# A change to a kernel

A Trainium2 kernel in Tile. Each change is traced through the code before it is run; then its result is given, and at the end why.

## The inputs

From the reference program:

~~~python
D_MODEL = 2048
BATCH = 1
SEQ = 256
DEPTH = 1
N_META = 16
CHUNK = 64
MIX_WIDTH = D_MODEL
GLA_WIDTH = MIX_WIDTH // 2
POOL_WIDTH = MIX_WIDTH - GLA_WIDTH
GLA_HEADS = 4
GLA_DV = GLA_WIDTH // GLA_HEADS
GLA_DK = GLA_DV // 2
GLA_KW = GLA_HEADS * GLA_DK
GATE_RANK = 16
GATE_TAU = 16.0
POOL_WINDOWS = (2, 4, 8, 16)
POOL_GROUPS = len(POOL_WINDOWS)
POOL_GC = POOL_WIDTH // POOL_GROUPS
D_FF = 4 * D_MODEL
EPS = 1e-6
SPLIT_POINTS = (
    GLA_KW,
    2 * GLA_KW,
    2 * GLA_KW + GLA_WIDTH,
    2 * GLA_KW + 2 * GLA_WIDTH,
    2 * GLA_KW + 2 * GLA_WIDTH + GATE_RANK,
)
D_IN = 2 * GLA_KW + 2 * GLA_WIDTH + GATE_RANK + POOL_WIDTH
kernel_name = "hybrid_gla_multiscale_pool_meta"
_drawn_inputs = setup_inputs
def setup_inputs(seed: int = 0) -> dict:
    key = jax.random.key(seed)
    ks = jax.random.split(key, 16)
    f32 = jnp.float32
    nrm = lambda k, shape, s: jax.random.normal(k, shape, f32) * s
    return {
        "x": nrm(ks[0], (BATCH, SEQ, D_MODEL), 1.0),
        "meta_tokens": nrm(ks[1], (N_META, D_MODEL), 1.0),
        "norm1_w": 1.0 + nrm(ks[2], (DEPTH, D_MODEL), 0.02),
        "w_in": nrm(ks[3], (DEPTH, D_MODEL, D_IN), D_MODEL ** -0.5),
        "gate_w2": nrm(ks[4], (DEPTH, GATE_RANK, GLA_KW), GATE_RANK ** -0.5),
        "gate_b": nrm(ks[5], (DEPTH, GLA_KW), 0.1),
        "gla_norm_w": 1.0 + nrm(ks[6], (DEPTH, GLA_DV), 0.02),
        "pool_w": nrm(ks[7], (DEPTH, POOL_GROUPS, POOL_GC, POOL_GC), POOL_GC ** -0.5),
        "pool_scale": 1.0 + nrm(ks[8], (DEPTH, POOL_WIDTH), 0.1),
        "w_out": nrm(ks[9], (DEPTH, MIX_WIDTH, D_MODEL), MIX_WIDTH ** -0.5),
        "norm2_w": 1.0 + nrm(ks[10], (DEPTH, D_MODEL), 0.02),
        "mlp_w1": nrm(ks[11], (DEPTH, D_MODEL, D_FF), D_MODEL ** -0.5),
        "mlp_w2": nrm(ks[12], (DEPTH, D_FF, D_MODEL), D_FF ** -0.5),
        "final_norm_w": 1.0 + nrm(ks[13], (D_MODEL,), 0.02),
    }
def setup_inputs(seed=0):
    import zlib
    import numpy as np
    out = dict(_drawn_inputs(seed))
    spreads = {}
    factors = {'norm1_w': 3.012,
     'gate_b': 3.486,
     'gla_norm_w': 20.308,
     'norm2_w': 10.806,
     'final_norm_w': 21.343,
     'pool_scale': 3.202}
    for name, (base, spread) in spreads.items():
        noise = np.random.default_rng([zlib.crc32(name.encode()), seed]).standard_normal(out[name].shape)
        drawn = base * np.exp(spread * noise) if base else spread * noise
        out[name] = __import__('jax').numpy.asarray(drawn.astype(out[name].dtype))
    for name, factor in factors.items():
        out[name] = (out[name] * factor).astype(out[name].dtype)
    return out
~~~

## The kernel

This version passes the check below.

~~~python
from contextlib import ExitStack
import concourse.bass as bass
import concourse.tile as tile
from concourse import mybir
from concourse._compat import with_exitstack
F32 = mybir.dt.float32
F32R = mybir.dt.float32r
I32 = mybir.dt.int32
AF = mybir.ActivationFunctionType
ALU = mybir.AluOpType
PSUM = bass.MemoryType.PSUM
P = 128
D = 2048
KD = D // P
S = 256
NT = S // P
META = 16
L = META + S
H = 4
DK = 128
DV = 256
RANK = 16
FF = 4 * D
GROUPS = 8
EPS = 1e-6
MAGIC = 0x5F3759DF
C_TRI, C_AFH, C_AFT, C_AFM, C_ID, C_ONE, C_MASK = 0, 128, 192, 320, 336, 464, 592
N_TRI, N_CONST = 336, 720
@with_exitstack
def hybrid_gla_pool_kernel(
    ctx: ExitStack,
    tc: tile.TileContext,
    wts: bass.AP,
    xT: bass.AP,
    x: bass.AP,
    meta: bass.AP,
    w_glr: bass.AP,
    gate_w2: bass.AP,
    rows: bass.AP,
    cols: bass.AP,
    pool_w: bass.AP,
    const: bass.AP,
    out: bass.AP,
):
    nc = tc.nc
    act, dve, pe = nc.scalar, nc.vector, nc.tensor
    cp = ctx.enter_context(tc.tile_pool(name="cp", bufs=1))
    big = ctx.enter_context(tc.tile_pool(name="big", bufs=1))
    mp = ctx.enter_context(tc.tile_pool(name="mp", bufs=4))
    rawp = ctx.enter_context(tc.tile_pool(name="rawp", bufs=3))
    hip = ctx.enter_context(tc.tile_pool(name="hip", bufs=4))
    lop = ctx.enter_context(tc.tile_pool(name="lop", bufs=4))
    accp = ctx.enter_context(tc.tile_pool(name="accp", bufs=4, space=PSUM))
    gpp = ctx.enter_context(tc.tile_pool(name="gpp", bufs=4, space=PSUM))
    gt = ctx.enter_context(tc.tile_pool(name="gt", bufs=4))
    gstack = ctx.enter_context(ExitStack())
    gq = gstack.enter_context(tc.tile_pool(name="gq", bufs=1))
    def acc():
        return accp.tile([P, 512], F32, tag="acc", name="acc")
    def gp():
        return gpp.tile([P, 512], F32, tag="gp", name="gp")
    def split(raw, hi, lo):
        act.copy(out=hi, in_=raw)
        dve.tensor_tensor(out=lo, in0=raw, in1=hi.bitcast(F32), op=ALU.subtract)
    side = []
    def idle():
        pass
    def run_side(n=1):
        for _ in range(min(n, len(side))):
            side.pop(0)()
    def raw_chunk(ci, parts=1):
        raw = rawp.tile([P, 2048], F32, tag="raw", name="raw")
        n = 2048 // parts
        for i in range(parts):
            nc.sync.dma_start(out=raw[:, i * n : (i + 1) * n], in_=wts[ci, :, i * n : (i + 1) * n])
        return raw
    def halves(raw):
        res = []
        for hf in range(2):
            hi = hip.tile([P, 1024], F32R, tag="hi", name="hi")
            lo = lop.tile([P, 1024], F32R, tag="lo", name="lo")
            split(raw[:, hf * 1024 : (hf + 1) * 1024], hi, lo)
            res.append((hi, lo))
        return res
    cst = cp.tile([P, N_CONST], F32, name="cst")
    ident = cst[:, C_ID : C_ID + P]
    col = cp.tile([P, 24], F32, name="col")
    n2, psc = col[:, 0:16], col[:, 16:24]
    one = cp.tile([P, 1], F32, name="one")
    dve.memset(one, 1.0)
    warm = cp.tile([P, 512], mybir.dt.bfloat16, name="warm")
    dve.memset(warm, 1.0)
    ps = gp()
    for _ in range(9):
        pe.matmul(ps, warm[:, :P], warm, start=True, stop=True)
    warm = cp.tile([P, 1], F32, name="warm1")
    act.activation(warm, one, AF.Exp)
    u_hi = big.tile([P, KD, L], F32R, tag="u_hi", name="u_hi")
    u_lo = big.tile([P, KD, L], F32R, tag="u_lo", name="u_lo")
    def load_x(k0, n):
        st = mp.tile([P, 4, L + 1], F32, tag="m", name="xTs")
        nc.sync.dma_start(out=st[:, :n], in_=xT[:, k0 : k0 + n, :])
        return st
    def make_u(k, st):
        w = st[:, L : L + 1]
        act.activation(u_hi[:, k, :], st[:, :L], AF.Copy, scale=w)
        dve.scalar_tensor_tensor(
            out=u_lo[:, k, :], in0=st[:, :L], scalar=w,
            in1=u_hi[:, k, :].bitcast(F32), op0=ALU.mult, op1=ALU.subtract,
        )
    early = gq.tile([P, 768], F32, tag="gw0", name="early")
    glr_raw, gb = early[:, 512:], early[:, :512]
    g2 = gq.tile([48, 512], F32, tag="gw1", name="g2")
    gnw = gq.tile([P, DV], F32, name="gnw")
    def rsqrt(dst, ssq, n, parts, w):
        v = cp.tile([P, w], F32, tag="rs_v", name="rs_v", bufs=2)[:parts]
        a = cp.tile([P, w], F32, tag="rs_a", name="rs_a", bufs=2)[:parts]
        dve.tensor_scalar(out=v, in0=ssq, scalar1=1.0 / n, scalar2=EPS, op0=ALU.mult, op1=ALU.add)
        dve.tensor_scalar(
            out=dst.bitcast(I32), in0=v.bitcast(I32), scalar1=-0.5, scalar2=float(MAGIC),
            op0=ALU.mult, op1=ALU.add,
        )
        for _ in range(3):
            dve.tensor_tensor(out=a, in0=v, in1=dst, op=ALU.mult)
            dve.scalar_tensor_tensor(out=a, in0=a, scalar=-0.5, in1=dst, op0=ALU.mult, op1=ALU.mult)
            dve.scalar_tensor_tensor(out=dst, in0=a, scalar=1.5, in1=dst, op0=ALU.add, op1=ALU.mult)
    ssq1 = cp.tile([P, 3], F32, name="ssq1")
    dve.memset(ssq1, 1.0)
    rstd = cp.tile([P, 3], F32, name="rstd")
    rbc = cp.tile([P, L], F32, name="rbc")
    def rms1():
        for t in range(3):
            n = P if t < 2 else META
            xn = mp.tile([P, D], F32, tag="m", name="xn")
            nc.sync.dma_start(out=xn[:n], in_=x[:, t, :] if t < 2 else meta)
            act.activation(xn[:n], xn[:n], AF.Square, accum_out=ssq1[:n, t : t + 1])
    def rms1_end():
        rsqrt(rstd, ssq1, D, P, 3)
    def rms1_rows():
        ps = gp()
        for t in range(3):
            n = P if t < 2 else META
            o = META + t * P if t < 2 else 0
            dg = gt.tile([P, P], F32, tag="sm", name="dg")
            dve.tensor_scalar(
                out=dg[:n, :n], in0=ident[:n, :n], scalar1=rstd[:n, t : t + 1], scalar2=None, op0=ALU.mult
            )
            pe.matmul(ps[:, o : o + n], cst[:n, C_ONE : C_ONE + P], dg[:n, :n], start=True, stop=True)
        dve.tensor_copy(out=rbc, in_=ps[:, :L])
    def ws_strip(raws, lo_t, side=None):
        n = L - lo_t
        ps = [acc(), acc()]
        for c, raw in enumerate(raws):
            if callable(raw):
                raw = raw()
            for hf, (hi, lo) in enumerate(halves(raw)):
                for j in range(4):
                    k = c * 8 + hf * 4 + j
                    for m in range(2):
                        o = ps[m][:, :n]
                        cs = slice(j * 256 + m * P, j * 256 + (m + 1) * P)
                        pe.matmul(o, hi[:, cs], u_hi[:, k, lo_t:L], start=k == 0, stop=False)
                        pe.matmul(o, hi[:, cs], u_lo[:, k, lo_t:L], start=False, stop=False)
                        pe.matmul(o, lo[:, cs], u_hi[:, k, lo_t:L], start=False, stop=k == KD - 1)
                run_side()
        return [p[:, :n] for p in ps]
    def as_chunk(ps, ci, a_hi, a_lo, off, ks, k0, first, last):
        hs = halves(raw_chunk(ci))
        for j in range(4):
            hi, lo = hs[j // 2]
            cs = slice((j % 2) * 512, (j % 2 + 1) * 512)
            k = k0 + j
            for t in range(NT):
                ts = slice(off + t * P, off + (t + 1) * P)
                st, sp = first and j == 0, last and j == 3
                pe.matmul(ps[t], a_hi[:, k, ts], hi[:, cs], start=st, stop=False)
                pe.matmul(ps[t], a_hi[:, k, ts], lo[:, cs], start=False, stop=False)
                pe.matmul(ps[t], a_lo[:, k, ts], hi[:, cs], start=False, stop=sp)
            if j % 2:
                run_side()
    kp = [acc() for _ in range(H)]
    for c in range(4):
        raw = rawp.tile([P, 2048], F32, tag="raw", name="raw")
        xs = {}
        if c == 0:
            steps = ((0, 1), (1, 1), (2, 2))
        else:
            steps = ((0, 4),)
        for o, n in steps:
            st = load_x(4 * c + o, n)
            for j in range(n):
                xs[o + j] = st[:, j]
            nc.sync.dma_start(
                out=raw[:, o * 512 : (o + n) * 512], in_=wts[c, :, o * 512 : (o + n) * 512]
            )
        w = []
        for hf in range(2):
            hi = hip.tile([P, 1024], F32R, tag="hi", name="hi")
            lo = lop.tile([P, 1024], F32R, tag="lo", name="lo")
            for j in (2 * hf, 2 * hf + 1):
                make_u(4 * c + j, xs[j])
                cs = slice((j % 2) * 512, (j % 2 + 1) * 512)
                split(raw[:, j * 512 : (j + 1) * 512], hi[:, cs], lo[:, cs])
            w.append((hi, lo))
        for jj in ((0,), (1,), (2, 3)) if c == 0 else ((0, 1), (2, 3)) if c < 3 else ((0, 1, 2, 3),):
            for m in range(H):
                for j in jj:
                    k = 4 * c + j
                    hi, lo = w[j // 2]
                    o = kp[m][:, :L]
                    cs = slice((j % 2) * 512 + m * P, (j % 2) * 512 + (m + 1) * P)
                    pe.matmul(o, hi[:, cs], u_hi[:, k, :], start=k == 0, stop=False)
                    pe.matmul(o, hi[:, cs], u_lo[:, k, :], start=False, stop=False)
                    pe.matmul(o, lo[:, cs], u_hi[:, k, :], start=False, stop=k == KD - 1)
    ci = 4
    nc.sync.dma_start(out=glr_raw, in_=w_glr)
    nc.sync.dma_start(out=cst, in_=const)
    nc.sync.dma_start(out=col, in_=cols)
    nc.sync.dma_start(out=g2, in_=gate_w2)
    nc.sync.dma_start(out=gb, in_=rows[:, 0:512].partition_broadcast(P))
    nc.sync.dma_start(out=gnw, in_=rows[:, 512:768].partition_broadcast(P))
    kT = [gq.tile([P, L], F32, name=f"kT{h}") for h in range(H)]
    for m in range(H):
        if m % 2:
            dve.tensor_copy(out=kT[m], in_=kp[m][:, :L])
        else:
            act.copy(out=kT[m], in_=kp[m][:, :L])
    def norm_k():
        for m in range(H):
            dve.tensor_tensor(out=kT[m], in0=kT[m], in1=rbc, op=ALU.mult)
    def norm_k_late():
        rms1_rows()
        norm_k()
    cr = gq.tile([P, N_TRI], F32R, name="cr")
    act.copy(out=cr, in_=cst[:, :N_TRI])
    side += [rms1, idle, idle, rms1_end, idle, norm_k_late]
    def ws_next(lo_t=0):
        nonlocal ci
        a, b = ci, ci + 1
        ci += 2
        return ws_strip([lambda: raw_chunk(a), lambda: raw_chunk(b)], lo_t)
    gl = gq.tile([P, KD, 48], F32R, tag="vn2", name="gl")
    glr_v = glr_raw.rearrange("p (k c) -> p k c", c=RANK)
    dve.memset(gl.bitcast(F32), 0.0)
    act.copy(out=gl[:, :, 0:16], in_=glr_v)
    dve.tensor_tensor(
        out=gl[:, :, 32:48], in0=glr_v, in1=gl[:, :, 0:16].bitcast(F32), op=ALU.subtract
    )
    ps = acc()
    for k in range(KD):
        pe.matmul(ps[:48, :L], gl[:, k, :], u_hi[:, k, :], start=k == 0, stop=False)
        pe.matmul(ps[:48, :L], gl[:, k, :], u_lo[:, k, :], start=False, stop=k == KD - 1)
    glrT = gq.tile([48, L], F32, name="glrT")
    act.copy(out=glrT, in_=ps[:48, :L])
    lgs = []
    def log_gates():
        lg, l_hi, l_lo = (mp.tile([P, 3, 512], d, tag="m", name="lg") for d in (F32, F32R, F32R))
        lgs.extend((l_hi, l_lo))
        g = mp.tile([P, 3, 512], F32, tag="m", name="g")
        dve.memset(g[:, 2], 0.0)
        for t in (2, 0, 1):
            n = P if t < 2 else META
            o = META + t * P if t < 2 else 0
            ps = gp()
            pe.matmul(ps[:n], glrT[:, o : o + n], g2, start=True, stop=True)
            dve.scalar_tensor_tensor(
                out=g[:n, t], in0=ps[:n], scalar=rstd[:n, t : t + 1], in1=gb[:n], op0=ALU.mult, op1=ALU.add
            )
        act.activation(lg, g, AF.Abs)
        act.activation(lg, lg, AF.Exp, scale=-1.0)
        act.activation(lg, lg, AF.Ln, bias=1.0)
        dve.scalar_tensor_tensor(out=lg, in0=g, scalar=0.0, in1=lg, op0=ALU.min, op1=ALU.subtract)
        split(lg, l_hi, l_lo)
    eG = [gq.tile([P, S], F32, name=f"eG{h}") for h in range(H)]
    ki = [gq.tile([P, S], F32, name=f"ki{h}") for h in range(H)]
    ke = [gq.tile([P, L], F32, name=f"ke{h}") for h in range(H)]
    ken = [gq.tile([P, 2 * DK], F32, name=f"ken{h}") for h in range(H)]
    dtot = gq.tile([P, H], F32, name="dtot")
    def gates(h, t):
        hs = slice(h * DK, (h + 1) * DK)
        ps = gp()
        if t < 2:
            n = 320 if t == 0 else 192
            r = cr[:, C_TRI : C_TRI + n]
            for i in range(2):
                pe.matmul(ps[:, :n], lgs[i][:, t, hs], r, start=i == 0, stop=i == 1)
            ts = slice(t * P, (t + 1) * P)
            act.activation(eG[h][:, ts], ps[:, 0:128], AF.Exp)
            act.activation(ki[h][:, ts], ps[:, 0:128], AF.Exp, scale=-1.0)
            act.activation(ke[h][:, 144 + 64 * t : 208 + 64 * t], ps[:, 128:192], AF.Exp)
            if t == 0:
                act.activation(ke[h][:, 16:144], ps[:, 192:320], AF.Exp)
        else:
            r = cr[:META, C_AFM : C_AFM + META]
            for i in range(2):
                pe.matmul(ps[:, :META], lgs[i][:META, 2, hs], r, start=i == 0, stop=i == 1)
            act.activation(ke[h][:, :META], ps[:, :META], AF.Exp)
            dve.tensor_tensor(out=ki[h], in0=kT[h][:, META:], in1=ki[h], op=ALU.mult)
            dve.tensor_tensor(out=ke[h][:, :144], in0=kT[h][:, :144], in1=ke[h][:, :144], op=ALU.mult)
            kv = ke[h][:, 144:].rearrange("p (t c) -> p t c", t=2)
            dve.tensor_tensor(
                out=kv, in0=kT[h][:, META:].rearrange("p (t c) -> p t c", t=2)[:, :, :64], in1=kv, op=ALU.mult
            )
            dve.tensor_tensor(
                out=dtot[:, h : h + 1], in0=eG[h][:, 63:64], in1=eG[h][:, 127:128], op=ALU.mult
            )
    def k_natural(h):
        ps = gp()
        pe.transpose(ps[:, :P], ke[h][:, META : META + P], ident)
        pe.transpose(ps[:META, P : 2 * P], ke[h][:, :META], ident)
        act.copy(out=ken[h][:, :P], in_=ps[:, :P])
        act.copy(out=ken[h][:META, P : 2 * P], in_=ps[:META, P : 2 * P])
    side += [log_gates, idle, idle]
    for h in range(H):
        for t in range(3):
            side.append(lambda h=h, t=t: gates(h, t))
    for h in range(H):
        side.append(lambda h=h: k_natural(h))
    vn = [gq.tile([P if t < 2 else META, H * DV], F32, tag=f"vn{t}", name=f"vn{t}") for t in range(3)]
    def values(i, p):
        vT = gt.tile([P, 544], F32, tag="tmp", name="vT")
        for m in range(2):
            dve.tensor_copy(out=vT[:, m * L : (m + 1) * L], in_=p[m])
        def back():
            for t in range(3):
                n = P if t < 2 else META
                o = META + t * P if t < 2 else 0
                ps = gp()
                for m in range(2):
                    pe.transpose(ps[:n, m * P : (m + 1) * P], vT[:, m * L + o : m * L + o + n], ident)
                act.activation(
                    vn[t][:, i * 256 : (i + 1) * 256], ps[:n, :256], AF.Copy, scale=rstd[:n, t : t + 1]
                )
        side.insert(0, back)
    for i in range(4):
        values(i, ws_next())
    qd = [gq.tile([P, S], F32, name=f"qd{h}") for h in range(H)]
    qi = [gq.tile([P, S], F32, name=f"qi{h}") for h in range(H)]
    st = mp.tile([P, H, 2, DV], F32, tag="m", name="st")
    sc = [gq.tile([P, S], F32, name=f"sc{h}") for h in range(H)]
    gw = [gq.tile([P, H * DV], F32, tag=f"gw{t}", name=f"gw{t}") for t in range(2)]
    ssqo = cp.tile([P, 2 * H], F32, name="ssqo")
    rso = cp.tile([P, 2 * H], F32, name="rso")
    def evac_q(h, p):
        dve.tensor_tensor(out=qd[h], in0=p, in1=rbc[:, META:], op=ALU.mult)
        dve.scalar_tensor_tensor(
            out=qd[h], in0=qd[h], scalar=float(DK) ** -0.5, in1=eG[h], op0=ALU.mult, op1=ALU.mult
        )
        qv, iv = (q[h].rearrange("p (t c) -> p t c", t=2) for q in (qd, qi))
        act.copy(out=iv[:, :, :64], in_=qv[:, :, :64])
        for t in range(2):
            dve.tensor_scalar(
                out=iv[:, t, 64:], in0=qv[:, t, 64:], scalar1=eG[h][:, t * P + 63 : t * P + 64],
                scalar2=None, op0=ALU.mult,
            )
    def states(h):
        vs = slice(h * DV, (h + 1) * DV)
        ps = gp()
        pe.matmul(ps[:, :DV], ken[h][:META, P : 2 * P], vn[2][:, vs], start=True, stop=True)
        act.copy(out=st[:, h, 0], in_=ps[:, :DV])
        ps = gp()
        pe.matmul(ps[:, :DV], ken[h][:, :P], vn[0][:, vs], start=True, stop=True)
        dve.scalar_tensor_tensor(
            out=st[:, h, 1], in0=st[:, h, 0], scalar=dtot[:, h : h + 1],
            in1=ps[:, :DV], op0=ALU.mult, op1=ALU.add,
        )
    def scores(h):
        ps = gp()
        dve.memset(sc[h], 0.0)
        for t in range(2):
            ts = slice(t * P, (t + 1) * P)
            pe.matmul(ps[:, ts], ki[h][:, ts], qd[h][:, ts], start=True, stop=True)
            pe.matmul(
                ps[:64, 256 + 64 * t : 320 + 64 * t], ke[h][:, 144 + 64 * t : 208 + 64 * t],
                qd[h][:, t * P + 64 : (t + 1) * P], start=True, stop=True,
            )
        for t in range(2):
            ts = slice(t * P, (t + 1) * P)
            dve.copy_predicated(
                out=sc[h][:, ts], mask=cst[:, C_MASK : C_MASK + P].bitcast(I32), data=ps[:, ts]
            )
        act.copy(
            out=sc[h][:64].rearrange("p (t c) -> p t c", t=2)[:, :, 64:],
            in_=ps[:64, 256:384].rearrange("p (t c) -> p t c", t=2),
        )
    def output(h, t):
        vs = slice(h * DV, (h + 1) * DV)
        ts = slice(t * P, (t + 1) * P)
        ps = gp()
        pe.matmul(ps[:, :DV], qi[h][:, ts], st[:, h, t], start=True, stop=False)
        pe.matmul(ps[:, :DV], sc[h][:, ts], vn[t][:, vs], start=False, stop=True)
        i = t * H + h
        junk = gt.tile([P, 544], F32, tag="tmp", name="junk")[:, :DV]
        act.activation(junk, ps[:, :DV], AF.Square, accum_out=ssqo[:, i : i + 1])
        dve.tensor_tensor(out=gw[t][:, vs], in0=ps[:, :DV], in1=gw[t][:, vs], op=ALU.mult)
    def evac_r(s, ps):
        for t in range(2):
            g = gw[t][:, s * 512 : (s + 1) * 512]
            act.activation(g, ps[t], AF.Silu, scale=rstd[:, t : t + 1])
            for h in range(2):
                dve.tensor_tensor(
                    out=g[:, h * DV : (h + 1) * DV], in0=g[:, h * DV : (h + 1) * DV], in1=gnw, op=ALU.mult
                )
    for i in range(2):
        p = ws_next(META)
        for m in range(2):
            evac_q(2 * i + m, p[m])
            side.append(lambda h=2 * i + m: states(h))
            side.append(lambda h=2 * i + m: scores(h))
    def evac_hl(hi, lo, ps):
        act.copy(out=hi, in_=ps)
        dve.tensor_tensor(out=lo, in0=ps, in1=hi.bitcast(F32), op=ALU.subtract)
    for s in range(2):
        rp = [acc(), acc()]
        for c in range(4):
            as_chunk(rp, ci, u_hi, u_lo, META, 4, 4 * c, c == 0, c == 3)
            ci += 1
        evac_r(s, rp)
        for h in (2 * s, 2 * s + 1):
            for t in range(2):
                side.append(lambda h=h, t=t: output(h, t))
    mg = []
    def gla_norm(t):
        rsqrt(rso[:, t * H : (t + 1) * H], ssqo[:, t * H : (t + 1) * H], DV, P, H)
        for h in range(H):
            vs = slice(h * DV, (h + 1) * DV)
            dve.tensor_scalar(
                out=gw[t][:, vs], in0=gw[t][:, vs], scalar1=rso[:, t * H + h : t * H + h + 1],
                scalar2=None, op0=ALU.mult,
            )
    def gla_T(t, b):
        if not mg:
            mg.append(mp.tile([P, 8, S], F32R, tag="m", name="mg_hi"))
            mg.append(mp.tile([P, 8, S], F32R, tag="m", name="mg_lo"))
        ps = gp()
        for j in range(4):
            k = b * 4 + j
            pe.transpose(ps[:, j * P : (j + 1) * P], gw[t][:, k * P : (k + 1) * P], ident)
        pv = ps.rearrange("p (j c) -> p j c", c=P)
        ts = slice(t * P, (t + 1) * P)
        evac_hl(mg[0][:, 4 * b : 4 * b + 4, ts], mg[1][:, 4 * b : 4 * b + 4, ts], pv)
    for t in range(2):
        side.append(lambda t=t: gla_norm(t))
        for b in range(2):
            side.append(lambda t=t, b=b: gla_T(t, b))
    mo = []
    def pooling(g, p):
        pu = gt.tile([P, 2, L], F32, tag="tmp", name="pu")
        for m in range(2):
            dve.tensor_tensor(out=pu[:, m], in0=p[m], in1=rbc, op=ALU.mult)
        pw = gt.tile([P, 2, 256], F32, tag="pw", name="pw", bufs=2)
        nc.sync.dma_start(out=pw, in_=pool_w[:, g])
        def rest():
            cur, lo = pu, 0
            for i in range(g + 1):
                w = 1 << i
                nxt = gt.tile([P, 2, L], F32, tag="tmp", name="win")
                lo += w
                dve.tensor_tensor(
                    out=nxt[:, :, lo:], in0=cur[:, :, lo:], in1=cur[:, :, lo - w : L - w], op=ALU.add
                )
                cur = nxt
            y = gt.tile([P, 2, L], F32, tag="tmp", name="y")[:, :, META:]
            dve.scalar_tensor_tensor(
                out=y, in0=cur[:, :, META:], scalar=1.0 / (2 << g), in1=pu[:, :, META:],
                op0=ALU.mult, op1=ALU.subtract,
            )
            wh = gt.tile([P, 4, 256], F32R, tag="wh", name="wh", bufs=1)
            wl = gt.tile([P, 4, 256], F32R, tag="wl", name="wl", bufs=1)
            split(pw, wh[:, :2], wl[:, :2])
            split(y, wh[:, 2:], wl[:, 2:])
            if not mo:
                mo.append(mp.tile([P, 8, S], F32R, tag="m", name="mo_hi"))
                mo.append(mp.tile([P, 8, S], F32R, tag="m", name="mo_lo"))
            for m in range(2):
                ps = gp()
                for k in range(2):
                    ms = slice(m * P, (m + 1) * P)
                    pe.matmul(ps[:, :S], wh[:, k, ms], wh[:, 2 + k], start=k == 0, stop=False)
                    pe.matmul(ps[:, :S], wh[:, k, ms], wl[:, 2 + k], start=False, stop=False)
                    pe.matmul(ps[:, :S], wl[:, k, ms], wh[:, 2 + k], start=False, stop=k == 1)
                c = 2 * g + m
                act.activation(mo[0][:, c], ps[:, :S], AF.Copy, scale=psc[:, c : c + 1])
                dve.scalar_tensor_tensor(
                    out=mo[1][:, c], in0=ps[:, :S], scalar=psc[:, c : c + 1],
                    in1=mo[0][:, c].bitcast(F32), op0=ALU.mult, op1=ALU.subtract,
                )
        return rest
    for g in range(4):
        p = ws_next()
        if g == 3:
            while side:
                side.pop(0)()
        side.append(pooling(g, p))
    gstack.close()
    lp = ctx.enter_context(tc.tile_pool(name="lp", bufs=1))
    zt = ctx.enter_context(tc.tile_pool(name="zt", bufs=3))
    h = lp.tile([P, NT, D], F32, name="h")
    for t in range(NT):
        nc.sync.dma_start(out=h[:, t, :], in_=x[:, t, :])
    fw = lp.tile([P, D], F32, name="fw")
    nc.gpsimd.dma_start(out=fw, in_=rows[:, 768 : 768 + D].partition_broadcast(P))
    dve.tensor_scalar(out=fw, in0=fw, scalar1=-1.0 / 8192.0, scalar2=None, op0=ALU.mult)
    ssq2 = cp.tile([P, NT, 4], F32, name="ssq2")
    rs2 = cp.tile([P, NT], F32, name="rs2")
    tot = cp.tile([P, NT], F32, name="tot")
    ssq3 = cp.tile([P, NT, 5], F32, name="ssq3")
    rs3 = cp.tile([P, NT], F32, name="rs3")
    u2_hi = big.tile([P, KD, S], F32R, tag="u_hi", name="u2_hi")
    u2_lo = big.tile([P, KD, S], F32R, tag="u_lo", name="u2_lo")
    def add_h(p, t, a, b, ssq=None):
        hs = h[:, t, a:b]
        dve.tensor_tensor(out=hs, in0=p, in1=hs, op=ALU.add)
        if ssq is not None:
            junk = zt.tile([P, 512], F32, tag="r", name="junk2")[:, : b - a]
            act.activation(junk, hs, AF.Square, accum_out=ssq)
    def turn4(src):
        ps = gp()
        for j in range(4):
            pe.transpose(ps[:, j * P : (j + 1) * P], src[:, j * P : (j + 1) * P], ident)
        return ps
    def make_u2(s, t):
        ps = turn4(h[:, t, s * 512 : (s + 1) * 512])
        ts = slice(t * P, (t + 1) * P)
        for j in range(4):
            k = 4 * s + j
            pj = ps[:, j * P : (j + 1) * P]
            act.activation(u2_hi[:, k, ts], pj, AF.Copy, scale=n2[:, k : k + 1])
            dve.scalar_tensor_tensor(
                out=u2_lo[:, k, ts], in0=pj, scalar=n2[:, k : k + 1],
                in1=u2_hi[:, k, ts].bitcast(F32), op0=ALU.mult, op1=ALU.subtract,
            )
    wo = {}
    for src, s in (("g", 0), ("g", 1), ("o", 0), ("o", 1), ("g", 2), ("o", 2), ("g", 3), ("o", 3)):
        if src == "g":
            wo[s] = [acc(), acc()]
        a = mg if src == "g" else mo
        for c in range(2):
            as_chunk(wo[s], ci, a[0], a[1], 0, 4, 4 * c, src == "g" and c == 0, src == "o" and c == 1)
            ci += 1
        if src == "o":
            for t in range(NT):
                add_h(wo[s][t], t, s * 512, (s + 1) * 512, ssq2[:, t, s : s + 1])
            for t in range(NT):
                side.append(lambda s=s, t=t: make_u2(s, t))
    for t in range(NT):
        dve.tensor_reduce(out=tot[:, t : t + 1], in_=ssq2[:, t, :], axis=mybir.AxisListType.X, op=ALU.add)
    rsqrt(rs2, tot, D, P, NT)
    dve.tensor_tensor(out=rs2, in0=rs2, in1=rs2, op=ALU.mult)
    rz = {}
    def mlp1(g):
        nonlocal ci
        z_hi = mp.tile([P, 8, S], F32R, tag="m", name="z_hi")
        z_lo = mp.tile([P, 8, S], F32R, tag="m", name="z_lo")
        rz[g] = (z_hi, z_lo)
        for s in range(2):
            ps = [acc(), acc()]
            for c in range(4):
                as_chunk(ps, ci, u2_hi, u2_lo, 0, 4, 4 * c, c == 0, c == 3)
                ci += 1
            for t in range(NT):
                r = zt.tile([P, 512], F32, tag="r", name="r")
                act.activation(r, ps[t], AF.Relu, scale=rs2[:, t : t + 1])
                q = zt.tile([P, 512], F32, tag="q", name="q")
                dve.scalar_tensor_tensor(
                    out=q, in0=ps[t], scalar=0.0, in1=r, op0=ALU.max, op1=ALU.mult
                )
                def back(s=s, t=t, q=q):
                    pv = turn4(q).rearrange("p (j c) -> p j c", c=P)
                    ts = slice(t * P, (t + 1) * P)
                    evac_hl(z_hi[:, 4 * s : 4 * s + 4, ts], z_lo[:, 4 * s : 4 * s + 4, ts], pv)
                side.append(back)
    def mlp2(g):
        nonlocal ci
        z_hi, z_lo = rz.pop(g)
        for s in range(4):
            ps = [acc(), acc()]
            for c in range(2):
                as_chunk(ps, ci, z_hi, z_lo, 0, 4, 4 * c, c == 0, c == 1)
                ci += 1
            for t in range(NT):
                add_h(ps[t], t, s * 512, (s + 1) * 512)
    mlp1(0)
    for g in range(1, GROUPS):
        mlp1(g)
        mlp2(g - 1)
    z_hi, z_lo = rz.pop(GROUPS - 1)
    e_hi = big.tile([P, KD, S], F32R, tag="u_hi", name="e_hi").rearrange("p k c -> p (k c)")
    e_lo = big.tile([P, KD, S], F32R, tag="u_lo", name="e_lo").rearrange("p k c -> p (k c)")
    def finish(t, n):
        dve.tensor_reduce(out=tot[:, t : t + 1], in_=ssq3[:, t, :n], axis=mybir.AxisListType.X, op=ALU.add)
        v, a, y = (cp.tile([P, 1], F32, name=f"fin{i}{t}") for i in range(3))
        dve.tensor_scalar(out=v, in0=tot[:, t : t + 1], scalar1=1.0 / D, scalar2=EPS, op0=ALU.mult, op1=ALU.add)
        dve.tensor_scalar(
            out=y.bitcast(I32), in0=v.bitcast(I32), scalar1=-0.5, scalar2=float(MAGIC), op0=ALU.mult, op1=ALU.add
        )
        f = 3.0
        for i in range(3):
            dve.scalar_tensor_tensor(out=a, in0=y, scalar=v, in1=y, op0=ALU.mult, op1=ALU.mult)
            o = y if i < 2 else rs3[:, t : t + 1]
            dve.scalar_tensor_tensor(out=o, in0=a, scalar=-f, in1=y, op0=ALU.add, op1=ALU.mult)
            f = 12.0 if i == 0 else 768.0
        for s in range(4):
            hs = h[:, t, s * 512 : (s + 1) * 512]
            if s % 2:
                act.activation(hs, hs, AF.Copy, scale=rs3[:, t : t + 1])
            else:
                dve.tensor_scalar(out=hs, in0=hs, scalar1=rs3[:, t : t + 1], scalar2=None, op0=ALU.mult)
            nc.sync.dma_start(out=out[t * P : (t + 1) * P, s * 512 : (s + 1) * 512], in_=hs)
    tail = []
    for s in range(4):
        ws = []
        for c in range(2):
            raw = raw_chunk(ci)
            ci += 1
            if s == 2:
                for hf in range(2):
                    o = c * 2048 + hf * 1024
                    hi, lo = e_hi[:, o : o + 1024], e_lo[:, o : o + 1024]
                    split(raw[:, hf * 1024 : (hf + 1) * 1024], hi, lo)
                    ws.append((hi, lo))
            else:
                ws += halves(raw)
        tail.append(ws)
        todo = ((0, (s,)), (1, (s,))) if s < 2 else () if s == 2 else ((0, (2, 3)), (1, (2, 3)))
        for t, strips in todo:
            for q in strips:
                parts = 2 if (t, q) == (1, 3) else 1
                w = 512 // parts
                for i in range(parts):
                    ps = acc()
                    for k in range(8):
                        hi, lo = tail[q][k // 2]
                        cs = slice((k % 2) * 512 + i * w, (k % 2) * 512 + (i + 1) * w)
                        ts = slice(t * P, (t + 1) * P)
                        pe.matmul(ps[:, :w], z_hi[:, k, ts], hi[:, cs], start=k == 0, stop=False)
                        pe.matmul(ps[:, :w], z_hi[:, k, ts], lo[:, cs], start=False, stop=False)
                        pe.matmul(ps[:, :w], z_lo[:, k, ts], hi[:, cs], start=False, stop=k == 7)
                    a = q * 512 + i * w
                    add_h(ps[:, :w], t, a, a + w, ssq3[:, t, q + i : q + i + 1])
                    dve.tensor_tensor(
                        out=h[:, t, a : a + w], in0=h[:, t, a : a + w], in1=fw[:, a : a + w], op=ALU.mult
                    )
            if s == 3:
                finish(t, 4 + t)
def _weights(np, w_in, w_out, w1, w2):
    def ws(a):
        n = a.shape[1] // 256
        b = a.reshape(2, 8, P, n, 256).transpose(3, 0, 2, 1, 4)
        return b.reshape(n * 2, P, 2048)
    def st(a):
        c, n = a.shape[0] // 512, a.shape[1] // 512
        b = a.reshape(c, 4, P, n, 512).transpose(3, 0, 2, 1, 4)
        return b.reshape(n, c, P, 2048)
    parts = [st(w_in[:, 512:1024]).reshape(-1, P, 2048), ws(w_in[:, 1024:2048]), ws(w_in[:, 0:512])]
    parts.append(st(w_in[:, 2048:3072]).reshape(-1, P, 2048))
    parts.append(ws(w_in[:, 3088:4112]))
    o = st(w_out)
    for s, half in ((0, 0), (1, 0), (0, 1), (1, 1), (2, 0), (2, 1), (3, 0), (3, 1)):
        parts.append(o[s, 2 * half : 2 * half + 2])
    a, b = st(w1), st(w2)
    def m1(g):
        parts.append(a[2 * g : 2 * g + 2].reshape(-1, P, 2048))
    def m2(g):
        parts.append(b[:, 2 * g : 2 * g + 2].reshape(-1, P, 2048))
    m1(0)
    for g in range(1, GROUPS):
        m1(g)
        m2(g - 1)
    m2(GROUPS - 1)
    return np.concatenate(parts, axis=0)
def _constants(np):
    c = np.zeros((P, N_CONST), np.float32)
    i = np.arange(P)
    same = (i[:, None] // 64) == (i[None, :] // 64)
    upto = same & (i[:, None] <= i[None, :])
    c[:, C_ID : C_ID + P] = np.eye(P)
    c[:, C_TRI : C_TRI + P] = upto / 16.0
    c[:, C_AFH : C_AFH + 64] = (same & (i[:, None] > i[None, :]))[:, :64] / 16.0
    c[:, C_AFT : C_AFT + P] = (i[:, None] > i[None, :]) / 16.0
    c[:, C_ONE : C_ONE + P] = 1.0
    c[:, C_MASK : C_MASK + P] = upto
    j = np.arange(META)
    c[:META, C_AFM : C_AFM + META] = (j[:, None] > j[None, :]) / 16.0
    return c
def kernel(**inputs):
    import numpy as np
    import concourse.bacc as bacc
    from concourse.bass_utils import run_bass_kernel_spmd
    f = {n: np.asarray(a) for n, a in inputs.items()}
    x, meta = f["x"][0], f["meta_tokens"]
    w_in = f["w_in"][0]
    seq = np.concatenate([meta, x], axis=0)
    g2 = np.zeros((48, 512), np.float32)
    g2[0:16] = f["gate_w2"][0]
    g2[32:48] = f["gate_w2"][0]
    arrays = {
        "wts": _weights(np, w_in, f["w_out"][0], f["mlp_w1"][0], f["mlp_w2"][0]),
        "xT": np.concatenate([seq, f["norm1_w"]], axis=0).T.reshape(KD, P, L + 1).transpose(1, 0, 2),
        "x": x.reshape(NT, P, D).transpose(1, 0, 2),
        "meta": meta,
        "w_glr": w_in[:, 3072:3088].reshape(KD, P, RANK).transpose(1, 0, 2).reshape(P, KD * RANK),
        "gate_w2": g2,
        "rows": np.concatenate([f["gate_b"][0], f["gla_norm_w"][0], f["final_norm_w"]])[None, :],
        "cols": np.concatenate(
            [f["norm2_w"][0].reshape(KD, P).T,
             f["pool_scale"][0].reshape(8, P).T], axis=1),
        "pool_w": f["pool_w"][0].reshape(4, 2, P, 256).transpose(2, 0, 1, 3),
        "const": _constants(np),
    }
    arrays = {f"in_{n}": np.ascontiguousarray(a) for n, a in arrays.items()}
    nc = bacc.Bacc("TRN2", target_bir_lowering=False, num_devices=1)
    args = [
        nc.dram_tensor(n, a.shape, mybir.dt.from_np(a.dtype), kind="ExternalInput").ap()
        for n, a in arrays.items()
    ]
    args.append(nc.dram_tensor("out_0", (S, D), F32, kind="ExternalOutput").ap())
    with tile.TileContext(nc) as tc:
        hybrid_gla_pool_kernel(tc, *args)
    r = run_bass_kernel_spmd(nc, [arrays], core_ids=[0])
    return np.asarray(r.results[0]["out_0"]).reshape(1, S, D)
~~~

## The check

Each version is built for the chip and then run in the instruction-level simulator with its race detector on. The run must end, and the outputs must be finite and agree with the reference within bounds. A version can fail by a data race, a semaphore race, a deadlock, NaN or inf, wrong values, a read of memory that it has not written, or a refusal by the build. The simulator fills memory that was never written with NaN and refuses most reads of bytes that still belong to an earlier tile. Tile gives a tile its slot at its first write; tiles of one tag take their slots in the order in which the code first writes them, while other ready work may be reordered; a deadlock over slots is found when the kernel is built.

## Change 1, to the kernel above

~~~diff
--- before.py
+++ after.py
@@ -128,12 +128,13 @@
     dve.memset(ssq1, 1.0)
     rstd = cp.tile([P, 3], F32, name="rstd")
     rbc = cp.tile([P, L], F32, name="rbc")
-    def rms1():
-        for t in range(3):
-            n = P if t < 2 else META
-            xn = mp.tile([P, D], F32, tag="m", name="xn")
-            nc.sync.dma_start(out=xn[:n], in_=x[:, t, :] if t < 2 else meta)
-            act.activation(xn[:n], xn[:n], AF.Square, accum_out=ssq1[:n, t : t + 1])
+    xn = {}
+    def rms1_load(t):
+        xn[t] = mp.tile([P, D], F32, tag="m", name="xn")
+        nc.sync.dma_start(out=xn[t] if t < 2 else xn[t][:META], in_=x[:, t, :] if t < 2 else meta)
+    def rms1_sum(t):
+        v = xn[t] if t < 2 else xn[t][:META]
+        act.activation(v, v, AF.Square, accum_out=ssq1[: P if t < 2 else META, t : t + 1])
     def rms1_end():
         rsqrt(rstd, ssq1, D, P, 3)
     def rms1_rows():
@@ -233,7 +234,13 @@
         norm_k()
     cr = gq.tile([P, N_TRI], F32R, name="cr")
     act.copy(out=cr, in_=cst[:, :N_TRI])
-    side += [rms1, idle, idle, rms1_end, idle, norm_k_late]
+    for t in range(3):
+        side.append(lambda t=t: rms1_sum(t))
+    side += [idle, rms1_end, idle, norm_k_late]
+    def first_loads():
+        for t in range(3):
+            rms1_load(t)
+    side.insert(0, first_loads)
     def ws_next(lo_t=0):
         nonlocal ci
         a, b = ci, ci + 1
@@ -312,8 +319,10 @@
         act.copy(out=ken[h][:META, P : 2 * P], in_=ps[:META, P : 2 * P])
     side += [log_gates, idle, idle]
     for h in range(H):
-        for t in range(3):
+        for t in range(2):
             side.append(lambda h=h, t=t: gates(h, t))
+    for h in range(H):
+        side.append(lambda h=h: gates(h, 2))
     for h in range(H):
         side.append(lambda h=h: k_natural(h))
     vn = [gq.tile([P if t < 2 else META, H * DV], F32, tag=f"vn{t}", name=f"vn{t}") for t in range(3)]
@@ -331,7 +340,7 @@
                 act.activation(
                     vn[t][:, i * 256 : (i + 1) * 256], ps[:n, :256], AF.Copy, scale=rstd[:n, t : t + 1]
                 )
-        side.insert(0, back)
+        side.insert(side.index(norm_k_late) + 1 if norm_k_late in side else 0, back)
     for i in range(4):
         values(i, ws_next())
     qd = [gq.tile([P, S], F32, name=f"qd{h}") for h in range(H)]
@@ -499,8 +508,10 @@
     for t in range(NT):
         nc.sync.dma_start(out=h[:, t, :], in_=x[:, t, :])
     fw = lp.tile([P, D], F32, name="fw")
-    nc.gpsimd.dma_start(out=fw, in_=rows[:, 768 : 768 + D].partition_broadcast(P))
-    dve.tensor_scalar(out=fw, in0=fw, scalar1=-1.0 / 8192.0, scalar2=None, op0=ALU.mult)
+    def load_fw():
+        nc.sync.dma_start(out=fw, in_=rows[:, 768 : 768 + D].partition_broadcast(P))
+    def scale_fw():
+        dve.tensor_scalar(out=fw, in0=fw, scalar1=-1.0 / 8192.0, scalar2=None, op0=ALU.mult)
     ssq2 = cp.tile([P, NT, 4], F32, name="ssq2")
     rs2 = cp.tile([P, NT], F32, name="rs2")
     tot = cp.tile([P, NT], F32, name="tot")
@@ -581,6 +592,7 @@
             for t in range(NT):
                 add_h(ps[t], t, s * 512, (s + 1) * 512)
     mlp1(0)
+    side += [load_fw, idle, idle, idle, scale_fw]
     for g in range(1, GROUPS):
         mlp1(g)
         mlp2(g - 1)
~~~

### Trace

1. The diff, hunk by hunk.
 - `rms1` becomes `rms1_load(t)` and `rms1_sum(t)`; three `xn` tiles (pool `mp`, tag "m", 4 slots) sit in a dict. `ssq1` columns 0..2 are written as before.
 - `side` starts with `first_loads`, three sums, idle, `rms1_end`, idle, `norm_k_late`: 8 entries instead of 6.
 - `gates(h, 2)` moves behind all `gates(h, 0..1)`; it touches `ki`, `ke`, `dtot`.
 - `back` is inserted after `norm_k_late` while that is queued, else at 0; it touches `vn`, `rstd`.
 - `fw` moves from a GpSimd DMA and immediate scaling to queued `load_fw` and `scale_fw` on the sync queue.
 - Five entries are appended to `side` after `mlp1(0)`.

2. Are the new operands legal and written first? For t < 2 the DMA writes all of `xn[t]` and the Square reads it all. For t = 2 the DMA writes 16 rows and the Square reads 16 rows. `ssq1` is preset by `dve.memset(ssq1, 1.0)`. The three loads need three "m" slots, and the earlier `xTs` tiles have their readers already in the code, so the slots come free. Closed.

3. Does `back` meet a written `rstd`? `ws_strip` pops once per half chunk, so 4 per strip.
 - Strip 0 pops `first_loads`, sum0, sum1, sum2. back0 goes behind `norm_k_late`.
 - Strip 1 pops idle, `rms1_end`, idle, `norm_k_late`. back1 goes to 0, ahead of back0.
 - Strip 2 pops back1, back0, `log_gates`, idle. back2 goes to 0.
 - Strip 3 pops back2, idle, gates(0,0), gates(0,1). back3 goes to 0.
 `rstd` is written in strip 1, before any `back`. The swapped order of back1 and back0 touches different columns of `vn`. Closed by `rms1_end` preceding them.

4. Does `evac_q` read an unwritten `eG`? The first q strip pops back3, gates(1,0), gates(1,1), gates(2,0); then `evac_q(0)` and `evac_q(1)` read `eG[0]` and `eG[1]`, both complete. The second pops gates(2,1), gates(3,0), gates(3,1), gates(0,2); `eG[2]` and `eG[3]` are complete. `gates(h, 2)` multiplies `ki` and `ke` in place, and their readers, `k_natural` and `scores`, come later in the queue. Closed by the FIFO order.

5. What is left in `side` when the pool strips begin? Entries ahead of the first `rest`: 8 at the start, 3 for `log_gates` and two idles, 12 gates, 4 `k_natural`, 4 backs, 8 states and scores, 8 outputs, 6 for `gla_norm` and `gla_T`. That is 53. Pops before the pool strips: 4 × 4 for values, 2 × 4 for q, and for r two strips of four chunks with two pops each (`if j % 2`), 16. That is 40, and the list never runs empty. So 13 entries are left, against 51 − 40 = 11 in the kernel before. The order is output(0,1), output(1,0), output(1,1), output(2,0), output(2,1), output(3,0), output(3,1), `gla_norm(0)`, two `gla_T`, `gla_norm(1)`, two `gla_T`.

6. The pool strips by hand; each pops 4, then `pooling(g, p)` writes its `pu` and appends its `rest`.
 - g = 0 pops output(0,1) to output(2,0), writes pu0, appends rest0. Ten entries remain.
 - g = 1 pops output(2,1), output(3,0), output(3,1), `gla_norm(0)`, writes pu1, appends rest1.
 - g = 2 pops `gla_T(0,0)`, `gla_T(0,1)`, `gla_norm(1)`, `gla_T(1,0)`, writes pu2, appends rest2. Left: `gla_T(1,1)`, rest0, rest1, rest2.
 - g = 3 pops `gla_T(1,1)`, rest0, rest1, rest2.
 In the kernel before, with 11 ahead, rest0 was the twelfth pop, inside the g = 2 strip, before pu2 was written.

7. Does tag "tmp" hold what rest0 needs? `gt` has `bufs=4`, and `pu`, `win`, `y`, `vT` and `junk` all use "tmp". The `vT` and `junk` tiles have all their readers earlier, so they free up. The first writes then run in code order pu0, pu1, pu2, win, y.
 - pu0, pu1 and pu2 are first written by the multiply with `rbc`, all before rest0: three slots.
 - rest0 with g = 0 makes one window: `nxt = gt.tile([P, 2, L], F32, tag="tmp", name="win")`, written from pu0: the fourth slot.
 - Then `y = gt.tile([P, 2, L], F32, tag="tmp", name="y")[:, :, META:]` is first written by the instruction with `in0=cur[:, :, META:]` and `in1=pu[:, :, META:]`. It needs a fifth slot.

8. Can any of the four be free by then? pu0 and win0 are inputs of the very instruction that writes y, so their release waits for it. pu1 is last read in rest1 and pu2 in rest2. Those also start with a `win` of the same tag, whose first write comes after y in code order, and first writes of one tag keep that order. So y waits for a slot that only y itself, or something behind it, can free. Reordering other ready work does not help, because pu0, pu1 and pu2 must be given slots before y. The same count for the kernel before gives pu0, pu1, win, y: exactly four, then rest1 with pu1, pu2 and two windows, again four. The two added queue entries push it over. This is a cycle over slots, found when the kernel is built.

9. The remaining places. Tag "m": `st` is last read by output(3,1) in the g = 1 strip, ahead of `mo` in code order, so that tag does not lock. Tags `gw0` and `gw1`: `gb` and `g2` are last read in `log_gates`, before `evac_r`. `fw`: `load_fw` and `scale_fw` pop during `mlp1(1)`, long before the tail's multiply by `fw`. The `fw` DMA does no cast or accumulate; the Trainium skill's DMA page says only those tie a plain DMA to GpSimd and that a source may repeat, so the sync queue is legal.

10. Forecast: the early hunks order their data correctly, but the lengthened queue delays rest0 by one strip, so three `pu` tiles, one window and `y` need five of four "tmp" slots. The wait is certain on every schedule and is met while building, before any value is computed. A deadlock is to be expected.

Verdict before the run: it deadlocks (chance of passing: 4 in 100).

### Result

The version deadlocked.

~~~text
DeadlockException: Deadlock detected!
Tile wh_2410 (needed by I-2412, InstTensorCopy from kernel.py::63) is waiting for a slot of tag 'wh' (without tag= or offset=, a tile's tag is its name) of pool 'gt' (bufs=1); all of that tag's slots are held by wh_2344.
Tile pw_2493 (needed by I-2494, InstDMACopy from kernel.py::461) is waiting for a slot of tag 'pw' (without tag= or offset=, a tile's tag is its name) of pool 'gt' (bufs=2); all of that tag's slots are held by pw_2108, pw_2271.
Tile y_2342 (needed by I-2343, InstTensorScalarPtr from kernel.py::473) is waiting for a slot of tag 'tmp' of pool 'gt' (bufs=4); all of that tag's slots are held by pu_1947, pu_2105, pu_2268, win_2340.
Tile acc_2617 (needed by I-2629, InstMatmult from kernel.py::177) is waiting for a slot of tag 'acc' (without tag= or offset=, a tile's tag is its name) of pool 'accp' (bufs=4); all of that tag's slots are held by acc_2273, acc_2274, acc_2513, acc_2514.
Tile hi_2689 (needed by I-2691, InstTensorCopy from kernel.py::63) is waiting for a slot of tag 'hi' (without tag= or offset=, a tile's tag is its name) of pool 'hip' (bufs=4); all of that tag's slots are held by hi_2621, hi_2625, hi_2655, hi_2659.
Tile raw_2821 (needed by I-2822, InstDMACopy from kernel.py::75) is waiting for a slot of tag 'raw' (without tag= or offset=, a tile's tag is its name) of pool 'rawp' (bufs=3); all of that tag's slots are held by raw_2687, raw_2721, raw_2761.
If the tiles on a line above must be live at the same time, raise bufs= for their tag or give some of them another tag.
  line 730, in kernel: with tile.TileContext(nc) as tc:
~~~

## Trying a fix

Steps 7 and 8 found this fault: `y_2342` is the fifth "tmp" tile, and `pu_1947`, `pu_2105`, `pu_2268` and `win_2340` are the four holders. The `wh`, `pw`, `acc`, `hi` and `raw` lines are waits behind it. Two queue entries must go; the two new spacers can.

~~~diff
--- before.py
+++ after.py
@@ -237,5 +237,5 @@
     for t in range(3):
         side.append(lambda t=t: rms1_sum(t))
-    side += [idle, rms1_end, idle, norm_k_late]
+    side += [rms1_end, norm_k_late]
     def first_loads():
         for t in range(3):
~~~

The queue then has 51 entries ahead of rest0 and 11 left after 40 pops, so rest0 runs before pu2 is written and four slots suffice. Strip 1 now pops `rms1_end`, `norm_k_late`, back0 and `log_gates`, in dependency order. Both q strips still find their `eG` written. The risk is `log_gates` needing four "m" slots sooner, but the `xn` readers precede it. `load_fw` has not yet been exercised by a run. Chance of passing: 91 in 100.

The patched version passed the check.

The run confirms the count for the check only; the patched version was not run on a chip. The patch cures the fault and keeps the rest of the change, at the price of two `idle` gaps around `rms1_end`. They are not "new spacers": three stood in `[rms1, idle, idle, rms1_end, idle, norm_k_late]`. Nor does the message say that entries "must" go: it offers "raise bufs=" or "another tag", though whether a fifth "tmp" slot would fit in SBUF is not counted here. `load_fw` and `scale_fw` have now run.

## Why change 1 failed

What decides the case is the rule in the check's text: a tile takes its slot at its first write, and tiles of one tag are first written in code order. Here the fifth tile is computed from two of the holders, and the other two holders await later `rest` calls, so no order of the ready work frees a slot. The same pooling lines were safe before the change through their 11 entries ahead.

On a chip. The build stops while the instructions are being ordered, so no program exists and nothing reaches a chip.

The trace in hindsight. The forecast was right. Steps 5 to 8 decided it, and the count of entries, the pop order and the list of holders in them hold against the code and the message. In step 1 only `load_fw` goes to the sync queue; `scale_fw` is a `dve` instruction. The failed build did not test steps 3 and 4, on `rstd` and `eG`; the patched version passed with right values, though in a pop order shortened by two entries.

To carry over. When entries are added to a queue of deferred work popped at a fixed rate, recount which pop reaches each deferred reader, and count the tiles of its tag that are still held there, together with those it writes itself that must be live at the same time, against that tag's bufs.
